# A change to a kernel

A Trainium2 kernel in raw Bass. Each change is traced through the code before it is run; then its result is given, and at the end why.

## The inputs

From the reference program:

~~~python
D_MODEL = 1024
BATCH = 1
SEQ = 256
DEPTH = 2
HEAD_DIM = 64
CONV_CH = 512
CONV_K = 3
FOX_HEADS = 8
FOX_WIDTH = FOX_HEADS * HEAD_DIM
EVEN_IN = 3 * CONV_CH + 3 * FOX_WIDTH + FOX_HEADS
Q_BLOCK = 128
NSA_GROUPS = 4
NSA_HPG = 4
NSA_HEADS = NSA_GROUPS * NSA_HPG
NSA_WIDTH = NSA_HEADS * HEAD_DIM
NSA_KV = NSA_GROUPS * HEAD_DIM
CMP_LEN = 32
CMP_STRIDE = 16
SLC_LEN = 64
SLC_TOPN = 16
WINDOW = 512
SLC_QCHUNK = 16
ODD_IN = NSA_WIDTH + 6 * NSA_KV + 3 * NSA_HEADS
REL_BUCKETS = 32
REL_MAX_DIST = 128
PEER_HEADS = 8
PEER_NKEYS = 128
PEER_EXPERTS = PEER_NKEYS * PEER_NKEYS
PEER_QDIM = 128
PEER_TOPK = 16
PEER_CHUNK = 128
N_EVEN = (DEPTH + 1) // 2
N_ODD = DEPTH // 2
EPS = 1e-6
NEG_INF = -1e30
FORCE_SCORE = 1e6
N_HEADS = D_MODEL // HEAD_DIM
SWA_Q_HEADS = N_HEADS // 2
SWA_KV_HEADS = max(1, SWA_Q_HEADS // 4)
MOBA_HEADS = N_HEADS - SWA_Q_HEADS
SWA_WIDTH = SWA_Q_HEADS * HEAD_DIM
SWA_KV_WIDTH = SWA_KV_HEADS * HEAD_DIM
MOBA_WIDTH = MOBA_HEADS * HEAD_DIM
def setup_inputs(seed=0):
    out = dict(first_inputs(seed))
    for name, value in second_inputs(seed + 1).items():
        if name != "x":
            out[name + "_2"] = value
    return out
def setup_inputs(seed=0):
    import zlib
    import numpy as np
    out = dict(_drawn_inputs(seed))
    spreads = {}
    factors = {'ada_b': 3.166,
     'even_q_g': 8.0,
     'even_k_g': 8.0,
     'odd_b_gate': 48.79,
     'odd_q_g': 8.0,
     'odd_k_g': 8.0,
     'odd_cmp_pos': 4.393,
     'ada_b_2': 2.764,
     'mix_b_in_2': 5.7,
     'attn_sinks_2': 4.736,
     'group_gain_2': 8.207,
     'rel_table': 4.234}
    for name, (base, spread) in spreads.items():
        noise = np.random.default_rng([zlib.crc32(name.encode()), seed]).standard_normal(out[name].shape)
        drawn = base * np.exp(spread * noise) if base else spread * noise
        out[name] = jnp.asarray(drawn.astype(out[name].dtype))
    for name, factor in factors.items():
        out[name] = (out[name] * factor).astype(out[name].dtype)
    return out
~~~

## The kernel

This version passes the check below. Parts that the changes do not touch are left out, as marked.

~~~python
import math
from contextlib import ExitStack
import numpy as np
import concourse.bass as bass
from concourse import mybir
F32 = mybir.dt.float32
F32R = mybir.dt.float32r
U32 = mybir.dt.uint32
ALU = mybir.AluOpType
ACT = mybir.ActivationFunctionType
AX = mybir.AxisListType
P = 128
S = 256
TT = S // P
D = 1024
KD = D // P
# ... lines 17 to 46 left out
NVEC = 30
# ... lines 48 to 74 left out
PHASES = ["mix0", "peer0", "mix1", "peer1", "ffn0", "hyb0", "ffn1", "ffn2", "hyb1", "ffn3"]
_SIZE = {"mix0": MIX0_UNITS, "mix1": MIX1_UNITS, "peer": PEER_UNITS, "ffn": FFN_UNITS, "hyb": HYB_UNITS}
def phase_units(name):
    return _SIZE[name] if name in _SIZE else _SIZE[name[:-1]]
def program(nc, xT, par, tab, vrow, cond, ada, stream, out):
    phases = PHASES
    start = {}
    units = 0
    for ph in phases:
# ... lines 84 to 89 left out
    split0, nsplit = {}, 0
    for ph in PHASES:
        split0[ph] = nsplit
        nsplit += {"p": 2 * NE - NPLAIN, "f": 3 * NF, "h": HYB_SPLIT, "m": 0}[ph[0]]
    xhi0, xlo0 = {}, {}
    xhis = xlos = 0
    for ph in PHASES:
        xhi0[ph], xlo0[ph] = xhis, xlos
# ... lines 98 to 101 left out
    for ph in PHASES[4:]:
        norm_no[ph] = k
        k += 2
    with ExitStack() as ctx:
# ... lines 106 to 117 left out
        ps = [ctx.enter_context(nc.psum_tensor(f"ps{i}", [P, 512], F32)) for i in range(8)]
        x = sb("x", [P, KD, S])
        hT = sb("hT", [P, KD, S])
        ring = sb("ring", [P, SLOTS, UNIT])
        mods = sb("mods", [P, NVEC, KD])
        prm = sb("prm", [P, NPAR])
        stat = sb("stat", [P, 2, S])
        acol = sb("acol", [P, KD])
# ... lines 126 to 204 left out
        cond_late = hT[:].rearrange("p a b -> p (a b)")[:, 0:D]
# ... lines 206 to 234 left out
        xlo = over("expert_x_low", "hT", [P, KD, S])
# ... lines 236 to 245 left out
        pq = stat
        xt = x[:].rearrange("p a b -> p (a b)").rearrange("p (t d) -> p t d", t=TT)
# ... lines 248 to 259 left out
        unit_done = sem("unit_done")
        setup_done = sem("setup_done")
        first_done = sem("first_done")
# ... lines 263 to 279 left out
        h_ready = sem("h_ready")
# ... lines 281 to 327 left out
        hx_ready = sem("hx_ready")
        hx_read = sem("hx_read")
# ... lines 330 to 366 left out
        xlo_ready = sem("xlo_ready")
# ... lines 368 to 378 left out
        def late_phase(ph):
            return PHASES.index(ph) >= 4
        def row_no(ph):
            return PHASES.index(ph) - 3
        def row_of(ph):
            return arow[:, 1 if ph.startswith("hyb") else 0, :]
        def row_arrived(ph):
            if ph.startswith("hyb"):
                return hyb_row_ready, 16 * (int(ph[-1]) + 1)
            return row_ready, 16 * (1 if ph == "peer1" else int(ph[-1]) + 2)
# ... lines 389 to 395 stand in the diff
            i = PHASES.index(ph) + 1
            return PHASES[i] if i < len(PHASES) and PHASES[i].startswith("hyb") else None
        def next_ffn(ph):
            i = phases.index(ph) + 1
            return phases[i] if i < len(phases) and phases[i].startswith("ffn") else None
        def cmp_cols(tt):
            o = (1 - tt) * P + CMP_LEN - 1
# ... lines 403 to 419 left out
        def wait_unit(pe, unit, it=0, per=0):
# ... lines 421 to 426 left out
        def parts_of(unit, n):
            if n in (split0["ffn0"] - 2, split0["ffn0"] - 1):
                return late[:, n % 2, :], low_of(unit)
            if n in (split0["ffn1"] + 2, split0["ffn2"] + 2, split0["ffn3"] + 2):
                return spare[:], low_of(unit)
            extra = late if n >= split0["ffn0"] else early
            four = n >= split0["ffn0"] or any(0 <= n - split0[ph] < DIRECT - NPLAIN for ph in ("peer0", "peer1"))
            return (extra if four and n % 4 >= 2 else whi)[:, n % 2, :], low_of(unit)
        def wait_used(eng, unit, it=0, per=0):
            eng.wait_ge(unit_done, it * per + unit + 1)
# ... lines 437 to 441 left out
        def _(sp):
# ... lines 443 to 454 left out
            with sp.Fori(1, rounds) as i:
                for s in range(SLOTS):
                    sp.wait_ge(unit_done, i * SLOTS + (s - SLOTS + 1))
                    sp.dma_start(ring[:, s], stream[i * SLOTS + s]).then_inc(loaded[s], 16)
            for u in range(rounds * SLOTS, first_late):
                sp.wait_ge(unit_done, u - SLOTS + 1)
                sp.dma_start(ring[:, u % SLOTS], stream[u]).then_inc(loaded[u % SLOTS], 16)
            rounds = (units - first_late) // LATE_SLOTS
            for k in range(min(LATE_SLOTS, units - first_late)):
                if k >= SLOTS:
                    sp.wait_ge(unit_done, first_late + k - LATE_SLOTS + 1)
                sp.dma_start(raw_of(first_late + k), stream[first_late + k]).then_inc(loaded_late[k], 16)
            if rounds > 1:
                with sp.Fori(1, rounds) as i:
                    for k in range(LATE_SLOTS):
                        sp.wait_ge(unit_done, i * LATE_SLOTS + (first_late + k - LATE_SLOTS + 1))
                        sp.dma_start(raw_of(first_late + k), stream[i * LATE_SLOTS + (first_late + k)]).then_inc(loaded_late[k], 16)
            for u in range(first_late + rounds * LATE_SLOTS, units):
                sp.wait_ge(unit_done, u - LATE_SLOTS + 1)
                sp.dma_start(raw_of(u), stream[u]).then_inc(loaded_late[(u - first_late) % LATE_SLOTS], 16)
            for tt in range(TT):
                sp.wait_ge(x_ready, KD * (len(phases) - 1) + 4 * (tt + 1))
                sp.dma_start(out[tt * P:(tt + 1) * P, :], xt[:, tt, :]).then_inc(out_done, 16)
# ... lines 478 to 484 stand in the diff
                    if h_from is not None:
                        pe.wait_ge(h_ready, h_from + kt + 1)
# ... lines 487 to 492 stand in the diff
                pe.wait_ge(wlo_ready, it * per + (n + 1))
                for kt in range(KD):
                    if x_from is not None and kt % 2 == 0:
                        pe.wait_ge(xlo_ready, x_from + kt // 2 + 1)
                    pe.matmul(out, hi[:, kt, :], xh[:, kt, :], start=(kt == 0), stop=False)
# ... lines 498 to 504 stand in the diff
                    pe.wait_ge(h_ready, h_from + kt + 1)
                    for out, (hi, lo) in zip(banks[:2], parts):
                        pe.matmul(out, hi[:, kt, :], xparts[:, 0, kt, :], start=(kt == 0), stop=False)
# ... lines 508 to 524 stand in the diff
                for tt in range(TT):
                    out = bank[:, tt * n:(tt + 1) * n]
                    for kt in range(KD):
                        mm = pe.matmul(out, hT[:, kt, tt * P:(tt + 1) * P], w[:, kt, 0:n],
                                       start=(kt == 0), stop=(kt == KD - 1 and brow is None))
                    if brow is not None:
                        mm = pe.matmul(out, ones[0:1, :], brow, start=False, stop=True)
                mm.then_inc(unit_done, 1)
            def busy(k, bank=ps[3]):
                for _ in range(k):
                    pe.matmul(bank[:, 0:P], ones, ones, start=True, stop=True)
            def sum_two(no, q):
                pe.wait_ge(sq_ready, 4 * no + q + 1)
                for kt in (2 * q, 2 * q + 1):
                    mm = pe.matmul(ps[0][:, 0:S], ones, sq[:, kt, :], start=(kt == 0), stop=(kt == KD - 1))
                if q == 3:
                    mm.then_inc(ss_ready, 1)
# ... lines 542 to 565 stand in the diff
                    toks = slice(tt * P, (tt + 1) * P)
                    for b in range(2):
                        cols = slice(b * 512, (b + 1) * 512)
                        for e, (hi, lo) in enumerate(parts):
                            for c, (part, w) in enumerate(((0, hi), (0, lo), (1, hi))):
                                if arrived and tt == b == 0:
                                    arrived(e, c)
                                mm = pe.matmul(ps[banks[tt][b]][:, :], lhs(e, part, toks), w[:, cols], start=False,
                                               stop=e == 1 and c == 2, skip_group_check=scaled)
                            if tt and b and e == 0:
                                mm.then_inc(unit_done, 1)
                        mm.then_inc(unit_done if tt and b else y_bank, 1)
# ... lines 578 to 599 left out
            def turn(g, k, inst):
                bank, pr = ps[6 + k % 2], prob[:, k % 2]
                pe.wait_ge(pn_ready, g + k + 1)
                if inst["kind"] == "cmp":
                    for tt in range(TT):
                        mm = pe.transpose(bank[0:NCMP, tt * P:(tt + 1) * P], pr[:, tt * NCMP:(tt + 1) * NCMP], ident)
                else:
                    for b in range(3):
                        mm = pe.transpose(bank[:, b * P:(b + 1) * P], pr[:, b * P:(b + 1) * P], ident)
                mm.then_inc(t_ready, 1)
# ... lines 610 to 624 left out
            def attend_pair(g, insts, before):
                for k in range(2):
                    turn(g, k, insts[k])
                for k in range(2):
                    attend(g, k, insts[k], before if k == 0 else ())
            def output(unit, first):
                for n in range(first, KD):
                    products(ps[4 + n // 2][:, (n % 2) * S:(n % 2 + 1) * S], unit + n, lambda kt: oT[:, kt, :])
            def spread(unit, n, f):
                hi, lo = parts_of(unit, n)
                pe.wait_ge(wlo_ready, n + 1)
                for tt in range(TT):
                    toks = slice(tt * P, (tt + 1) * P)
                    for c, (part, w) in enumerate(((0, hi), (0, lo), (1, hi))):
# ... lines 639 to 641 left out
                mm.then_inc(unit_done, 1)
            def spread_t(unit, n, a, it, per, first, last):
                hi, lo = parts_of(unit, n)
                pe.wait_ge(whi_ready, it * per + (n + 1))
                pe.wait_ge(ahi_ready, it * per + (a + 1))
                for tt in range(TT):
                    toks = slice(tt * P, (tt + 1) * P)
                    for c, (act_part, w) in enumerate(((ahi, hi), (ahi, lo), (alo, hi))):
# ... lines 650 to 656 left out
                mm.then_inc(unit_done, 1)
            def mix0(u):
                h = lambda kt: hT[:, kt, :]
                pe.wait_ge(ada_read, 2)
                busy(13, ps[4])
                products(ps[5][0:8, 0:S], u, h, m=8, h_from=0)
                u += 1
                for m in range(8):
                    if m >= 4:
                        pe.wait_ge(hn_out, m - 3)
                    products(ps[MIX0_BANK[m % 4]][:, 0:S], u + m, h)
# ... lines 668 to 680 left out
                def conv(c):
# ... lines 682 to 688 left out
                    products(ps[c % 2][:, 0:S], u + c, h)
# ... lines 690 to 698 left out
                for k in range(9):
# ... lines 700 to 709 left out
                    if k < 8:
                        turn(0, k, insts[k])
# ... lines 712 to 718 left out
                mm.then_inc(unit_done, 1)
                output(u, 1)
            def mix1(u):
                h = lambda kt: hT[:, kt, :]
                hn = hn0["mix1"]
                g = att0["mix1"]
                for n in range(8):
                    if n >= 4:
                        pe.wait_ge(hn_out, hn + n - 3)
                    products(ps[n % 4][:, 0:S], u + n, h, h_from=KD * norm_no_h["mix1"] if n == 0 else None)
# ... lines 729 to 773 left out
                def fill(j):
                    if j < 4:
                        if j >= 2:
                            pe.wait_ge(kv_raw, j - 1)
                        products(ps[2 + j % 2][:, 0:S], u + j, h)
# ... lines 779 to 781 left out
                    elif j < 14:
                        a, q = divmod(MIX1_COMPRESS.index(j), 4)
# ... lines 784 to 794 left out
                        mm.then_inc(unit_done, 1)
# ... lines 796 to 808 left out
                    elif j >= 20:
# ... lines 810 to 818 left out
                        if e:
                            mm.then_inc(unit_done, 1)
# ... lines 821 to 841 left out
                for k in range(49):
# ... lines 843 to 846 left out
                    if PIECE0 <= k < PIECE0 + 24:
# ... lines 848 to 853 left out
                        if j % 8 == 7:
                            pe.wait_ge(y_part, j + 1)
                            pe.sem_inc(unit_done, 2)
# ... lines 857 to 869 left out
                    if n in (4, 6):
                        sum_two(norm_no["peer1"], n // 2 - 2)
                pe.wait_ge(y_part, 32)
                pe.sem_inc(unit_done, 2)
                sum_two(norm_no["peer1"], 2)
                sum_two(norm_no["peer1"], 3)
            def hyb(ph, l, u):
# ... lines 877 to 883 stand in the diff
                products_split(ps[3][:, 0:S], u + 3, n, xparts[:, 0], xparts[:, 1], x_from=xlo0[ph])
                u, n = u + 4, n + 1
                pe.wait_ge(v_ready, 4 + 5 * l + 1)
                def out_row(j, tts):
                    hi, lo = parts_of(u + 14 + j, n + 11 + j)
                    pe.wait_ge(wlo_ready, n + 12 + j)
                    pe.wait_ge(og_low, KD * l + (2 * j + 1 if j < 4 else 2 * (j - 4) + 2))
                    for tt in tts:
                        toks = slice(tt * P, (tt + 1) * P)
                        for c, (part, w) in enumerate(((0, hi), (0, lo), (1, hi))):
# ... lines 894 to 900 left out
                    if 1 in tts:
                        mm.then_inc(unit_done, 1)
# ... lines 903 to 943 left out
                busy(15, ps[2])
            def ffn(ph, no, u):
                n = split0[ph]
                def column(c, it):
                    pe.wait_ge(ffn_h, it * 4 + (NF * no + c + 1))
                    for w in range(2):
# ... lines 950 to 956 stand in the diff
                        column(c, i)
                u, n = u + 2 * NF, n + 2 * NF
                for f in range(NF - 2):
                    pe.wait_ge(hlo_ready, NF * no + f + 1)
                    spread(u + f, n + f, f)
                pe.wait_ge(hlo_ready, NF * (no + 1))
# ... lines 963 to 966 left out
            def peer(ph, l, u):
                h = lambda kt: hT[:, kt, :]
                keys = pc("keys", l * NE, NE)
                def query(hd):
                    products(ps[hd % 2][:, 0:S], u + hd, h, h_from=KD * norm_no_h[ph] if hd == 0 else None)
# ... lines 972 to 986 left out
                n = split0[ph] - NPLAIN
                for e in range(NPLAIN):
                    pe.wait_ge(gelu_ready, NE * l + e + 1)
                    products(ps[e % 2][:, 0:S], u + e, h, freed=h_free if e == NPLAIN - 1 else None)
# ... lines 991 to 993 left out
                def expert_first(k):
                    parts = [[w.rearrange("p (k n) -> p k n", k=KD) for w in parts_of(u + k + e, n + k + e)] for e in range(2)]
                    pe.wait_ge(xhi_ready, xhi0[ph] + 4)
                    for e, (hi, lo) in enumerate(parts):
# ... lines 998 to 1000 left out
                        for kt in range(KD):
                            pe.matmul(out, hi[:, kt, :], xhi[:, kt, :], start=(kt == 0), stop=False)
                            pe.matmul(out, lo[:, kt, :], xhi[:, kt, :], start=False, stop=False)
                    for e, (hi, lo) in enumerate(parts):
                        out = ps[(k + e) % 2][:, 0:S]
                        for kt in range(KD):
                            if e == 0 and kt % 2 == 0:
                                pe.wait_ge(xlo_ready, xlo0[ph] + kt // 2 + 1)
                            mm = pe.matmul(out, hi[:, kt, :], xlo[:, kt, :], start=False, stop=(kt == KD - 1))
                        mm.then_inc(unit_done, 1)
# ... lines 1011 to 1025 left out
                for k in range(DIRECT, DIRECT + BEFORE):
                    if k == DIRECT + 2:
                        for tt in range(TT):
                            pe.wait_ge(route_ready, TT * l + tt + 1)
                            for w, out in enumerate((ps[4][:, 0:S], route_j, route_g)):
# ... lines 1031 to 1083 left out
            for ph in phases:
# ... lines 1085 to 1090 left out
                if ph == "mix0":
                    pe.wait_ge(tab_ready, 1)
                    for a, name in enumerate(("rel", "rel2")):
# ... lines 1094 to 1105 left out
                elif ph.startswith("ffn"):
                    ffn(ph, int(ph[-1]), u)
# ... lines 1108 to 1110 left out
        def _(act):
            def high(unit, n, it=0, per=0):
                hi, _ = parts_of(unit, n)
                wait_unit(act, unit, it, per)
                nc.scalar.copy(hi, raw_of(unit)).then_inc(whi_ready, 1)
# ... lines 1116 to 1118 left out
            def norm_in(no, ph):
                i = phases.index(ph)
# ... lines 1121 to 1126 left out
                nc.scalar.activation(stat[:, 0], ps[0][:, 0:S], ACT.Sqrt, bias=eps, scale=1.0 / D).then_inc(std_ready, 1)
                if ph.startswith("peer"):
                    have(ACT.Gelu_apprx_tanh)
            def shift(ph, vec):
                n = norm_no_h[ph]
                for kt in range(KD):
                    act.wait_ge(mid_ready, KD * n + kt + 1)
                    nc.scalar.activation(hT[:, kt, :], hT[:, kt, :], ACT.Identity, bias=mods[:, vec, kt:kt + 1]).then_inc(h_ready, 1)
            def turned_in(ph):
                for kt in range(KD):
                    act.wait_ge(hx_ready, KD * (PHASES.index(ph) - 4) + kt + 1)
                    out = xparts[:, 0, kt, :] if ph.startswith("ffn") else hT[:, kt, :]
                    nc.scalar.activation(out, hx(kt), ACT.Identity, bias=mods[:, vec_of(ph), kt:kt + 1],
                                         scale=acol[:, kt:kt + 1]).then_inc(h_ready, 1)
            def x_square(ph, k):
                act.wait_ge(x_ready, KD * PHASES.index(ph) + 2 * (k + 1))
                nc.scalar.activation(junk[:, k, :], piece_of(xt, k), ACT.Square, accum_out=x_sum[:, k:k + 1]).then_inc(x_squared, 1)
            def x_first_half(ph):
                act.wait_ge(x_ready, KD * PHASES.index(ph) + 4)
                nc.scalar.activation(junk[:, 0:2, :], xt[:, 0, :].rearrange("p (q n) -> p q n", q=2), ACT.Square,
# ... lines 1147 to 1149 left out
            def x_second_half(ph):
                act.drain()
                act.wait_ge(x_halved, PHASES.index(ph) - 2)
                nc.scalar.activation(x_root[:, 1:2], x_sum[:, 3:4], ACT.Sqrt, bias=x_half[:, 1:2], scale=1.0 / D).then_inc(x_rooted, 1)
            def norm_out(ph, unit_last):
                no = PHASES.index(ph) - 4
# ... lines 1156 to 1179 left out
            def next_high(ph, unit_last):
                nxt = next_ffn(ph)
                for k in range(3 if nxt else 0):
                    wait_used(act, unit_last - 3 + min(k, 1))
                    high(start[nxt] + k, split0[nxt] + k)
# ... lines 1185 to 1207 left out
            def attention(g, insts):
                exps(g, 0, insts[0])
                exps(g, 1, insts[1])
                for k, inst in enumerate(insts):
# ... lines 1212 to 1329 left out
            def hyb(ph, l, u):
                n = split0[ph]
                act.drain()
                for q in range(4):
                    nc.scalar.copy(xparts[:, 0, 2 * q:2 * q + 2, :], hT[:, 2 * q:2 * q + 2, :]).then_inc(xhi_ready, 1)
# ... lines 1335 to 1397 left out
            def ffn(ph, no, u):
                n = split0[ph]
# ... lines 1400 to 1402 left out
                def column(c, it=0, per=0, seen=0):
# ... lines 1404 to 1406 left out
                    if c == 0:
                        act.wait_ge(first_done, 2 * no + 2)
# ... lines 1409 to 1427 left out
            def peer(ph, l, u):
# ... lines 1429 to 1439 left out
                n = split0[ph] - NPLAIN
                act.wait_ge(x_saved, 16 * (l + 1))
                for q in range(4):
                    nc.scalar.copy(xhi[:, 2 * q:2 * q + 2, :], hT[:, 2 * q:2 * q + 2, :]).then_inc(xhi_ready, 1)
# ... lines 1444 to 1461 left out
                for j in range(DIRECT):
                    gelu(j)
                    if j in EXP_AFTER:
                        tt = EXP_AFTER.index(j)
# ... lines 1466 to 1507 left out
                for k in range(NE - ends, NE - 2):
# ... lines 1509 to 1512 left out
                    if l and k in (NE - 7, NE - 6):
                        act.wait_ge(x_turned, 1)
                        for e in (0, 1) if k == NE - 7 else (2, 3):
                            c = nc.scalar.copy(piece_of(xt, e), ps[e][:, :])
# ... lines 1517 to 1521 left out
                if l:
# ... lines 1523 to 1528 left out
                    high(start[nxt] + 2, split0[nxt] + 2)
# ... lines 1530 to 1537 left out
            for ph in phases:
# ... lines 1539 to 1546 left out
                if ph.startswith("ffn"):
# ... lines 1548 to 1555 left out
                elif ph.startswith("ffn"):
                    ffn(ph, int(ph[-1]), u)
# ... lines 1558 to 1563 left out
        def _(dve):
            V = nc.vector
            def low(unit, n, it=0, per=0):
                hi, lo = parts_of(unit, n)
                dve.wait_ge(whi_ready, it * per + (n + 1))
                V.tensor_tensor(out=lo, in0=raw_of(unit), in1=hi, op=ALU.subtract).then_inc(wlo_ready, 1)
            def norm_low(ph, xl, xh, freed=None):
                for q in range(4):
                    if freed is not None and q < 3:
                        dve.wait_ge(h_free, freed + q + 1)
                    elif freed is not None:
                        wait_used(dve, start[ph] + PH + NPLAIN - 1)
                    dve.wait_ge(xhi_ready, xhi0[ph] + q + 1)
                    V.tensor_tensor(out=xl[:, 2 * q:2 * q + 2, :], in0=hT[:, 2 * q:2 * q + 2, :],
                                    in1=xh[:, 2 * q:2 * q + 2, :], op=ALU.subtract).then_inc(xlo_ready, 1)
            def norm_in(ph, vec, gain):
                V.scalar_tensor_tensor(out=acol[:], in0=mods[:, vec + 1, :], scalar=1.0, in1=gain, op0=ALU.add, op1=ALU.mult)
                if ph != "mix0":
                    dve.wait_ge(std_ready, norm_no[ph] + 1)
                    V.reciprocal(stat[:, 1], stat[:, 0])
                dve.drain()
                for kt in range(KD):
                    V.scalar_tensor_tensor(out=hT[:, kt, :], in0=x[:, kt, :], scalar=acol[:, kt:kt + 1], in1=stat[:, 1],
                                           op0=ALU.mult, op1=ALU.mult).then_inc(mid_ready, 1)
            def gain_of(ph):
                vec = vec_of(ph)
                V.scalar_tensor_tensor(out=acol[:], in0=mods[:, vec + 1, :], scalar=1.0,
                                       in1=pc("pre", KD * ((norm_no[ph] - 4) // 2), KD), op0=ALU.add, op1=ALU.mult)
            def gate_columns(ph):
                hybrid = ph.startswith("hyb")
                V.scalar_tensor_tensor(out=gate_cols[:, int(hybrid)], in0=mods[:, vec_of(ph) + 2, :], scalar=1.0 if hybrid else 0.5,
                                       in1=pc("post", KD * ((norm_no[ph] - 4) // 2), KD), op0=ALU.mult,
                                       op1=ALU.mult).then_inc(gate_made, 1)
            def halved(out, sums, semaphore, count, signal, constant=EPS):
                dve.wait_ge(semaphore, count)
                V.tensor_scalar(out, sums, 1.0 / D, constant, ALU.mult, ALU.add).then_inc(signal, 1)
            def x_halved_of(ph):
                no = PHASES.index(ph) - 3
                halved(x_half[:, 1:2], x_sum[:, 2:3], x_squared, 2 * no + 1, x_halved)
            def x_scaled_of(ph, tt):
                no = PHASES.index(ph) - 3
                dve.wait_ge(x_rooted, TT * no + tt + 1)
                V.reciprocal(x_inv[:, tt:tt + 1], x_root[:, tt:tt + 1])
                dve.drain()
# ... lines 1608 to 1623 stand in the diff
                else:
                    wait_used(dve, start[ph] + phase_units(ph) - 1)
            def add_gated(ph):
                nxt = next_ffn(ph)
                low(start[nxt] + 1, split0[nxt] + 1)
                row = row_of(ph)
                dve.wait_ge(*row_arrived(ph))
# ... lines 1631 to 1636 left out
                def add(k):
                    V.tensor_tensor(out=piece_of(xt, k), in0=piece_of(xt, k), in1=piece_of(yt, k), op=ALU.add).then_inc(x_ready, 2)
                for k in range(4):
                    gated(k)
                    add(k)
# ... lines 1642 to 1644 left out
            def add_normed(ph):
                no = PHASES.index(ph) - 4
# ... lines 1647 to 1649 left out
                for k in range(2 if nxt else 0):
                    low(start[nxt] + k, split0[nxt] + k)
# ... lines 1652 to 1663 left out
                def add(k):
                    V.scalar_tensor_tensor(out=piece_of(xt, k), in0=piece_of(yt, k), scalar=y_inv[:, k // 2:k // 2 + 1],
                                           in1=piece_of(xt, k), op0=ALU.mult, op1=ALU.add).then_inc(x_ready, 2)
# ... lines 1667 to 1670 left out
                add(0)
                y_halved_of(1)
                add(1)
# ... lines 1674 to 1676 left out
                add(2)
                add(3)
# ... lines 1679 to 1685 left out
            def add_plain(ph, vec):
# ... lines 1687 to 1691 left out
                for n in range(KD):
                    if turned:
                        dve.wait_ge(y_turned, 4 * int(ph[-1]) + n // 2 + 1)
                    V.scalar_tensor_tensor(out=x[:, n, :], in0=y_of(n, 0 if turned else 4), scalar=mods[:, vec + 2, n:n + 1], in1=x[:, n, :],
                                           op0=ALU.mult, op1=ALU.add).then_inc(x_ready, 1)
# ... lines 1697 to 1704 left out
            def lowest(g, k, inst):
# ... lines 1706 to 1709 left out
                for tt in range(TT):
# ... lines 1711 to 1720 left out
                    m = V.tensor_tensor_reduce(out=neg[:, b, cols], in0=bank[:, cols], in1=bias, scale=1.0, scalar=first,
                                               op0=ALU.add, op1=ALU.min, accum_out=negm[:, b, tt:tt + 1])
                m.then_inc(neg_ready, 1)
            def normalize(g, k, inst):
                b = k % 2
                dve.wait_ge(exp_ready, g + k + 1)
                if "sink" in inst:
                    V.tensor_tensor(out=rows[:, b, :], in0=rows[:, b, :], in1=sink_e[:, b, :], op=ALU.add)
# ... lines 1729 to 1744 left out
            def ada_unit(c, k, n, cond_row):
# ... lines 1746 to 1752 left out
                V.tensor_tensor_reduce(out=w, in0=w, in1=cond_row, scale=1.0, scalar=0.0, op0=ALU.mult, op1=ALU.add,
                                       accum_out=vsum[:, c, k:k + 1]).then_inc(ada_used, 1)
            def ada_take(v, c):
                dve.drain()
                V.tensor_tensor(out=mods[:, v, :], in0=vsum[:, c, :],
                                in1=pc("adab").rearrange("p (v k) -> p v k", v=NVEC)[:, v, :], op=ALU.add).then_inc(ada_read, 1)
# ... lines 1759 to 1763 left out
            def mix0(u):
                V.memset(u_pad[:, 0:2], 0.0)
                dve.wait_ge(tab_read, 1)
                for a, name in enumerate(("mask", "mask2")):
                    m0 = TAB[name][0]
                    m = V.tensor_tensor(out=erow[0:16, a, :], in0=ps[2 + a][0:16, :], in1=tabs[0:16, m0:m0 + 512], op=ALU.add)
                m.then_inc(tab_ready, 1)
                wait_used(dve, u)
                V.tensor_scalar(ftmp[0:8, 0, :], ps[5][0:8, 0:S], pc("bf")[0:8, :], None, ALU.add)
# ... lines 1773 to 1796 left out
                V.tensor_tensor_scan(cum[0:8, :], ftmp[0:8, 2, :], ftmp[0:8, 1, :], 0.0, ALU.mult, ALU.add).then_inc(cum_ready, 1)
# ... lines 1798 to 1800 left out
                def conv_mid(r):
# ... lines 1802 to 1808 left out
                    V.scalar_tensor_tensor(out=conv_t[:, 1, :], in0=u_pad[:, 1:S + 1], scalar=wc[1], in1=conv_t[:, 0, :],
                                           op0=ALU.mult, op1=ALU.add)
                    dve.drain()
                    V.scalar_tensor_tensor(out=conv_t[:, 0, :], in0=u_pad[:, 2:S + 2], scalar=wc[2], in1=conv_t[:, 1, :],
                                           op0=ALU.mult, op1=ALU.add)
# ... lines 1814 to 1835 left out
            def mix1(u, vec):
# ... lines 1837 to 1849 left out
                V.tensor_tensor(out=gsum, in0=ps[7][:, 0:TT * 48].rearrange("p (a b) -> p a b", a=TT),
                                in1=pc("bgate").unsqueeze(1).to_broadcast([P, TT, 48]), op=ALU.add).then_inc(gate_z, 1)
                g3 = gates[:].rearrange("p t (h y) -> p t h y", y=3)
                g6 = gates[:].rearrange("p t (a f j y) -> p t a f j y", a=2, f=2, j=4)
                def lowest1(k):
# ... lines 1855 to 1862 left out
                    for tt in range(TT):
# ... lines 1864 to 1868 left out
                        m = V.tensor_tensor_reduce(out=neg3[b][:, cols], in0=bank[:, cols], in1=bias, scale=1.0, scalar=FMAX,
                                                   op0=ALU.add, op1=ALU.min, accum_out=negm3[:, b, tt:tt + 1])
# ... lines 1871 to 1884 left out
                def add_piece(j, bank):
                    n = j % KD
                    dve.wait_ge(y_part, j + 1)
                    return V.scalar_tensor_tensor(out=x[:, n, :], in0=bank[:, 0:S], scalar=mods[:, vec + 2, n:n + 1],
                                                  in1=x[:, n, :], op0=ALU.mult, op1=ALU.add)
# ... lines 1890 to 1895 left out
                for k in range(48):
# ... lines 1897 to 1906 left out
                    if k in (20, 24, 36):
                        take_pair((20, 24, 36).index(k))
# ... lines 1909 to 1915 left out
            def hyb(ph, l, u):
                bcol = prm[:, COL["mixb"][0] + 13 * l:COL["mixb"][0] + 13 * l + 13]
                def project(out, bank, col, scale):
                    V.tensor_scalar(out, bank[:, 0:S], col, scale, ALU.add, ALU.mult).then_inc(q_ready, 1)
# ... lines 1920 to 1923 left out
                n = split0[ph]
                norm_low(ph, xparts[:, 1], xparts[:, 0])
                low(u + 3, n)
                wait_used(dve, u)
                project(ks[:, 1], ps[1], bcol[:, 4:5], 1.0)
                low(u + 4, n + 1)
                wait_used(dve, u + 3)
                project(qs[:, 0], ps[3], bcol[:, 0:1], -SCALE)
                low(u + 5, n + 2)
# ... lines 1933 to 1941 left out
                for i in range(4):
# ... lines 1943 to 1949 left out
                    low(b + 2, m + 2)
# ... lines 1951 to 1962 left out
                    if i == 3:
                        low(b + 3, m + 3)
# ... lines 1965 to 1969 left out
                    if i < 3:
                        low(b + 4, m + 3)
                    for k in range(2):
                        normalize(g, k, causal[k])
                    low(b + 5 if i < 3 else b + 4, m + 4)
# ... lines 1975 to 1978 left out
                low(u + 3, n + 3)
                low(u + 4, n + 4)
# ... lines 1981 to 1986 left out
                for j in range(5, KD):
                    low(u + j, n + j)
            def ffn(ph, no, u):
                n = split0[ph]
                m = ADA_FFN + 32 * no
                for f in range(NF):
                    e = f % 2
                    g, k = u + 2 * f, n + 2 * f
                    low(g + 3, k + 3)
# ... lines 1996 to 2002 left out
                    if f == 0:
                        dve.wait_ge(first_done, 2 * no + 2)
                    V.tensor_tensor(out=hid[:, e, :], in0=ps[2 * e + 1][:, 0:S], in1=sl[:, e, :],
                                    op=ALU.mult).then_inc(ffn_h, 1)
                    low(g + 4, k + 4)
# ... lines 2008 to 2011 left out
                for f in range(NF - 2):
                    if f < NF - 3:
                        low(u + f + 3, n + f + 3)
# ... lines 2015 to 2021 left out
                    if f == 12 and ph != phases[-1]:
                        gain_of(phases[phases.index(ph) + 1])
            def peer(ph, l, u):
                u += PH
                n = split0[ph] - NPLAIN
                steps, lows = [0], [NPLAIN + POOL_LOWS]
                def step():
# ... lines 2029 to 2033 left out
                    if steps[0] >= PLAIN_STEPS and lows[0] < DIRECT + 2:
                        low(u + lows[0], n + lows[0])
# ... lines 2036 to 2041 left out
                def gates(tt):
                    dve.wait_ge(rexp_out, TT * l + tt + 1)
                    e3 = r_out[:, tt, 2, :].rearrange("p (h k) -> p h k", h=PH)
                    V.tensor_reduce(r_sum, e3, AX.X, ALU.add)
# ... lines 2046 to 2068 left out
                for tt in range(TT):
# ... lines 2070 to 2090 left out
                    for h in groups(PH, 3):
                        V.tensor_tensor(out=cand[:, h], in0=sv4[:, h, 0, :].unsqueeze(2).to_broadcast([P, TOPK, TOPK]),
                                        in1=sv4[:, h, 1, :].unsqueeze(1).to_broadcast([P, TOPK, TOPK]), op=ALU.add)
# ... lines 2094 to 2120 left out
                    for w in range(2):
                        for c in range(0, PH, 2):
# ... lines 2123 to 2132 left out
                            V.tensor_reduce(r_out[:, tt, w, k0:k0 + 2 * TOPK], eq, AX.X, ALU.add)
# ... lines 2134 to 2154 left out
                for j in range(DIRECT, DIRECT + BEFORE):
                    low(u + j + 2, n + j + 2)
# ... lines 2157 to 2169 left out
                with dve.Fori(0, SINGLE // 4) as i:
                    for e in range(4):
                        weigh(e, i, 4)
                        low(u + DIRECT + BEFORE + e + 2, n + DIRECT + BEFORE + e + 2, i, 4)
# ... lines 2174 to 2246 left out
            for ph in phases:
                vec = vec_of(ph)
# ... lines 2249 to 2270 left out
        def _(pool):
            G = nc.gpsimd
            def low(unit, n):
                hi, lo = parts_of(unit, n)
                pool.wait_ge(whi_ready, n + 1)
                G.tensor_tensor(out=lo, in0=raw_of(unit), in1=hi, op=ALU.subtract).then_inc(wlo_ready, 1)
# ... lines 2277 to 2290 left out
            def mix1():
                g = att0["mix1"]
                pool.wait_ge(x_ready, KD * phases.index("mix1"))
# ... lines 2294 to 2305 left out
                def blocks(a):
                    pool.wait_ge(kv_raw, 2 * a + 2)
                    for c in range(2):
                        src = kcv[:, 2 * a + c, :]
                        toks = bass.AP(src.tensor, src.offset, [list(src.ap[0]), [1, CMP_LEN], [16, NCMP]])
                        G.tensor_tensor(out=blk[:, a, :, c, :], in0=toks,
                                        in1=pc("pos", a * CMP_LEN, CMP_LEN).unsqueeze(2).to_broadcast([P, CMP_LEN, NCMP]),
                                        op=ALU.add).then_inc(blk_ready, 1)
# ... lines 2314 to 2323 left out
            def hyb(ph, l):
                pool.wait_ge(x_ready, KD * phases.index(ph))
                if l == 0:
                    pool.dma_start(vr[0:1, :, :, :], vrow).then_inc(vr_in, 16)
                def add_squares(r):
# ... lines 2329 to 2331 left out
                    G.tensor_tensor(out=sq[:, first, :], in0=sq[:, first, :], in1=sq[:, chunk, :], op=ALU.add).then_inc(osq_added, 1)
# ... lines 2333 to 2343 left out
            def peer(ph, l):
                pool.wait_ge(x_ready, KD * phases.index(ph))
# ... lines 2346 to 2353 left out
                parts = [gate_hi[:].bitcast(F32), gate_lo[:]]
# ... lines 2355 to 2365 left out
                pool.wait_ge(unit_done, start[ph] + PH + NE)
# ... lines 2367 to 2369 left out
                for q in range(m, m + 48):
                    if q >= m + SLOTS:
                        pool.wait_ge(ada_used, q - SLOTS + 1)
                    else:
                        pool.wait_ge(unit_done, start[ph] + PH + NE + 1 + q - m)
# ... lines 2375 to 2381 left out
            def ffn(ph, no):
                if no == 0:
                    pool.wait_ge(x_ready, KD * phases.index(ph))
# ... lines 2385 to 2424 left out
norm_no_h = {ph: i for i, ph in enumerate(PHASES)}
# ... lines 2426 to 2447 left out
def weight_stream(a):
# ... lines 2449 to 2467 left out
    def ffn(l, n):
# ... lines 2469 to 2493 left out
def packed_params(a):
# ... lines 2495 to 2510 left out
    parts = {
# ... lines 2512 to 2558 left out
~~~

## The check

Each version is built for the chip and then run in the instruction-level simulator with its race detector on. The run must end, and the outputs must be finite and agree with the reference within bounds. A version can fail by a data race, a semaphore race, a deadlock, NaN or inf, wrong values, a read of memory that it has not written, or a refusal by the build. The simulator fills memory that was never written with NaN and refuses most reads of bytes that still belong to an earlier tile.

## Change 1, to the kernel above

~~~diff
--- before.py
+++ after.py
@@ -389,7 +389,7 @@
         def piece_of(a, k):
             return a[:, k // 2, k % 2 * 512:(k % 2 + 1) * 512]
         def hx(kt):
-            return ps[4 + kt % 4][:, kt // 4 * S:(kt // 4 + 1) * S]
+            return ps[(4, 5, 6, 7, 3)[kt % 5]][:, kt // 5 * S:(kt // 5 + 1) * S]
         def banks_of(ph):
             return HYB_BANK if ph.startswith("hyb") else Y_BANK
         def next_hyb(ph):
@@ -478,7 +478,7 @@
             sp.wait_ge(out_done, 16 * TT)
         @block.tensor
         def _(pe):
-            def products(out, unit, rhs, it=0, per=0, m=P, h_from=None, freed=None):
+            def products(out, unit, rhs, it=0, per=0, m=P, h_from=None, freed=None, after=None):
                 w = slot_of(unit)
                 wait_unit(pe, unit, it, per)
                 for kt in range(KD):
@@ -487,6 +487,8 @@
                     mm = pe.matmul(out, w[:, kt, 0:m], rhs(kt), start=(kt == 0), stop=(kt == KD - 1))
                     if freed is not None and kt in (1, 3, 5):
                         mm.then_inc(freed, 1)
+                    if after:
+                        after(kt)
                 mm.then_inc(unit_done, 1)
             def products_split(out, unit, n, xh, xl, it=0, per=0, x_from=None):
                 hi, lo = (w.rearrange("p (k n) -> p k n", k=KD) for w in parts_of(unit, n))
@@ -498,7 +500,7 @@
                     pe.matmul(out, hi[:, kt, :], xl[:, kt, :], start=False, stop=False)
                     mm = pe.matmul(out, lo[:, kt, :], xh[:, kt, :], start=False, stop=(kt == KD - 1))
                 mm.then_inc(unit_done, 1)
-            def products_first(banks, unit, n, x_from, h_from):
+            def products_first(banks, unit, n, x_from, h_from, after):
                 parts = [[w.rearrange("p (k n) -> p k n", k=KD) for w in parts_of(unit + e, n + e)] for e in range(3)]
                 pe.wait_ge(wlo_ready, n + 2)
                 for kt in range(KD):
@@ -508,17 +510,18 @@
                         mm = pe.matmul(out, lo[:, kt, :], xparts[:, 0, kt, :], start=False, stop=False)
                         if kt == KD - 1:
                             mm.then_inc(unit_done, 1)
+                    after(kt)
                 pe.wait_ge(wlo_ready, n + 3)
                 out, (hi, lo) = banks[2], parts[2]
                 for kt in range(KD):
                     pe.matmul(out, hi[:, kt, :], xparts[:, 0, kt, :], start=(kt == 0), stop=False)
                     pe.matmul(out, lo[:, kt, :], xparts[:, 0, kt, :], start=False, stop=False)
-                for e, (out, (hi, lo)) in enumerate(zip(banks, parts)):
-                    for kt in range(KD):
-                        if e == 0:
-                            pe.wait_ge(xlo_ready, x_from + kt + 1)
+                for kt in range(KD):
+                    pe.wait_ge(xlo_ready, x_from + kt + 1)
+                    for e, (out, (hi, lo)) in enumerate(zip(banks, parts)):
                         mm = pe.matmul(out, hi[:, kt, :], xparts[:, 1, kt, :], start=False, stop=(kt == KD - 1))
-                    mm.then_inc(first_done if e < 2 else unit_done, 1)
+                        if kt == KD - 1:
+                            mm.then_inc(first_done if e < 2 else unit_done, 1)
             def products_t(bank, unit, n=P, it=0, per=0, brow=None):
                 w = slot_of(unit)
                 wait_unit(pe, unit, it, per)
@@ -542,24 +545,26 @@
             def sum_squares(no):
                 for q in range(4):
                     sum_two(no, q)
+            def turn_tile(tt, kt):
+                return pe.matmul(hx(kt)[:, tt * P:(tt + 1) * P], xt[:, tt, kt * P:(kt + 1) * P], stat[:, tt, 0:P],
+                                 start=True, stop=True)
             def turn_x(ph):
                 i = PHASES.index(ph)
-                ffn_before = sum(a.startswith("ffn") for a in PHASES[:i])
-                def turn(tt, kt):
-                    return pe.matmul(hx(kt)[:, tt * P:(tt + 1) * P], xt[:, tt, kt * P:(kt + 1) * P], stat[:, tt, 0:P],
-                                     start=True, stop=True)
                 pe.wait_ge(x_scaled, TT * (i - 4) + 1)
                 for kt in range(5):
-                    turn(0, kt)
+                    turn_tile(0, kt)
                 pe.wait_ge(x_scaled, TT * (i - 4) + 2)
-                for kt in range(KD):
-                    if kt >= 4:
-                        pe.wait_ge(h_ready, KD * norm_no_h[ph] + kt - 3)
-                        if ph.startswith("ffn"):
-                            pe.wait_ge(hx_read, KD * ffn_before + kt - 3)
-                    turn(1, kt).then_inc(hx_ready, 1)
+                for kt in range(5):
+                    turn_tile(1, kt).then_inc(hx_ready, 1)
                     if kt < 3:
-                        turn(0, kt + 5)
+                        turn_tile(0, kt + 5)
+            def turn_more(ph, kt):
+                i = PHASES.index(ph)
+                if kt < 3:
+                    pe.wait_ge(h_ready, KD * norm_no_h[ph] + kt + 1)
+                    if ph.startswith("ffn"):
+                        pe.wait_ge(hx_read, KD * int(ph[-1]) + kt + 1)
+                    turn_tile(1, kt + 5).then_inc(hx_ready, 1)
             def finish(unit, n, banks, lhs, arrived=None, scaled=False):
                 parts = [parts_of(unit + e, n + e) for e in range(2)]
                 for tt in range(TT):
@@ -877,7 +882,7 @@
                 h = lambda kt: hT[:, kt, :]
                 n = split0[ph]
                 q0 = 13 * l
-                products(ps[1][:, 0:S], u, h, h_from=KD * norm_no_h[ph])
+                products(ps[1][:, 0:S], u, h, h_from=KD * norm_no_h[ph], after=lambda kt: turn_more(ph, kt))
                 pe.wait_ge(vr_in, 16)
                 products_t(ps[2], u + 1, brow=vr[0:1, l, 0, :])
                 products_t(ps[0], u + 2, brow=vr[0:1, l, 1, :])
@@ -950,7 +955,8 @@
                         products_split(ps[2 * (c % 2) + w][:, 0:S], u + 2 * c + w, n + 2 * c + w,
                                        xparts[:, 0], xparts[:, 1], it, 8)
                 pe.wait_ge(ffn_h, NF * no + 2)
-                products_first([ps[w][:, 0:S] for w in range(3)], u, n, xlo0[ph], KD * norm_no_h[ph])
+                products_first([ps[w][:, 0:S] for w in range(3)], u, n, xlo0[ph], KD * norm_no_h[ph],
+                               lambda kt: turn_more(ph, kt))
                 products_split(ps[3][:, 0:S], u + 3, n + 3, xparts[:, 0], xparts[:, 1])
                 with pe.Fori(0, NF // 4) as i:
                     for c in range(2, 6):
@@ -1608,16 +1614,23 @@
                 V.tensor_scalar(stat[:, tt, 0:P], ident, x_inv[:, tt:tt + 1], None, ALU.mult).then_inc(x_scaled, 1)
             def turned_in(ph):
                 vec = vec_of(ph)
-                for q in range(4):
-                    for kt in (2 * q, 2 * q + 1):
-                        dve.wait_ge(h_ready, KD * norm_no_h[ph] + kt + 1)
-                        V.tensor_scalar(hT[:, kt, :], hx(kt), acol[:, kt:kt + 1], mods[:, vec, kt:kt + 1], ALU.mult,
-                                        ALU.add).then_inc(hx_read, 1)
-                    dve.drain()
+                def whole(kt):
+                    dve.wait_ge(h_ready, KD * norm_no_h[ph] + kt + 1)
+                    V.tensor_scalar(hT[:, kt, :], hx(kt), acol[:, kt:kt + 1], mods[:, vec, kt:kt + 1], ALU.mult,
+                                    ALU.add).then_inc(hx_read, 1)
+                def rest(q):
                     V.tensor_tensor(out=xparts[:, 1, 2 * q:2 * q + 2, :], in0=hT[:, 2 * q:2 * q + 2, :],
                                     in1=xparts[:, 0, 2 * q:2 * q + 2, :], op=ALU.subtract).then_inc(xlo_ready, 2)
-                    if q == 1:
-                        low(start[ph] + 2, split0[ph] + 2)
+                for kt in range(6):
+                    whole(kt)
+                low(start[ph] + 2, split0[ph] + 2)
+                rest(0)
+                rest(1)
+                whole(6)
+                whole(7)
+                rest(2)
+                dve.drain()
+                rest(3)
             def y_arrived(ph, k):
                 if k < 3:
                     dve.wait_ge(y_bank, 3 * row_no(ph) + k + 1)
~~~

### Trace

1. The diff, hunk by hunk.
   - `hx`: the bank changes from `4 + kt % 4` to `(4,5,6,7,3)[kt % 5]`, and the half from `kt // 4` to `kt // 5`. It touches PSUM banks 3 to 7.
   - `products`: a new `after` callback, called after each `kt` matmul.
   - `products_first`: takes `after`; the low pass is now ordered by `kt` outside and bank inside. It touches ps[0..2], `xlo_ready`, `first_done` and `unit_done`.
   - `turn_x` / `turn_more`: the second-tile turns of kt 5..7 move into the first matmuls of the phase. They touch `hx_ready`, `h_ready` and `hx_read`.
   - `hyb` and `ffn` calls: pass `turn_more`.
   - DVE `turned_in`: six `whole`, one `low`, then `rest` pieces, with one drain left. It touches `hT`, `xparts[:, 1]`, `hx_read`, `xlo_ready` and `wlo_ready`.

2. `hx` by value, with S = 256. kt 0,1,2,3,4 go to banks 4,5,6,7,3, columns 0:256. kt 5,6,7 go to banks 4,5,6, columns 256:512. Each stays within 512 fp32 columns, and no two kt share columns. The pairs sharing a bank are now (0,5), (1,6), (2,7). Before they were (0,4), (1,5), (2,6), (3,7).

3. `turn_x` on the PE queue, by hand. After the first `x_scaled`, `turn_tile(0, 0..4)` writes columns 0:128 of banks 4,5,6,7,3. After the second, the sequence is:
   - T(1,0) to bank 4 columns 128:256, `hx_ready` +1
   - T(0,5) to bank 4 columns 256:384, no wait
   - T(1,1) to bank 5, `hx_ready` +1
   - T(0,6) to bank 5 columns 256:384, no wait
   - T(1,2) to bank 6, `hx_ready` +1
   - T(0,7) to bank 6 columns 256:384, no wait
   - T(1,3) to bank 7 and T(1,4) to bank 3, each with `hx_ready` +1

4. Is T(0,5) ordered against the reader of `hx(0)`? The ACT reader runs `act.wait_ge(hx_ready, KD * (PHASES.index(ph) - 4) + kt + 1)`, then activates from `hx(kt)`. For ffn0 and kt = 0 the wait is `hx_ready >= 1`, which T(1,0) alone satisfies. From that moment ACT may read bank 4 across all 128 partitions, while PE issues T(0,5) into bank 4 on the same 128 partitions. The waits on `h_ready` and `hx_read` stand in `turn_more`, which guards only `turn_tile(1, kt + 5)`. Nothing in front of `turn_tile(0, kt + 5)` waits for ACT.

5. Do disjoint columns save it? ACT reads 0:256 and PE writes 256:384. The Trainium skill's PSUM page says a TensorE write and a ScalarE read in one bank and one 32-partition quadrant collide even at disjoint columns. It says the hardware raises an error rather than arbitrating, and that guarding must go by bank and quadrant. The disjoint columns do not close the question.

6. Did the earlier version have the same overlap? There T(0,5) went to `ps[4 + 5 % 4]` = bank 5, issued after T(1,0) and before T(1,1). Bank 5 then held `hx(1)`, which had not been announced, so ACT could not read it. T(0,6) went to bank 6 before T(1,2), and T(0,7) to bank 7 before T(1,3). T(0,4) shared bank 4 with kt 0, but it was issued before T(1,0), so its write landed before the announcement, since matmuls complete in program order. T(1,4) waited `h_ready` for kt 0. Each bank was therefore safe. The new map keeps the `kt + 5` order while its period becomes 5, so each early turn hits exactly the bank just announced.

7. The same for the other trips: `hx_ready >= 2` releases the read of bank 5 next to T(0,6), and `>= 3` releases bank 6 next to T(0,7). This repeats in all six late phases. In ffn phases DVE also reads `hx(0)`, after `h_ready` 1, and no edge from T(0,5) reaches it before T(1,1) announces. ACT could be late and miss the overlap in time, but no semaphore forces that.

8. Bank 3 as a new target. `turn_tile(0, 4)` writes ps[3] after `x_scaled`. Could an earlier reader still hold ps[3]? For peer1, ACT copies ps[0..3] into `xt` before the squares from which the scale is made, so that read precedes it. For the later phases the values of `Y_BANK` and `HYB_BANK` and some lines of the tails are left out, so this stays undecided. The next writer of ps[3] in ffn is `products_split(ps[3]...)`, after `products_first` has waited `xlo_ready` to 8; `rest(3)` follows every `whole`, and each `whole` follows the ACT read of the same kt. In hyb, `norm_low` needs the ACT copies of all of `hT`, so that is ordered too.

9. `turn_more`: for kt 0,1,2 it waits `h_ready` kt+1 and, in ffn, `hx_read` 8*no + kt + 1. `int(ph[-1])` is 0,1,2,3 for ffn0..3, equal to the old `ffn_before`. Could this deadlock? T(1,5) needs `whole(0)`, which needs `h_ready` 1, which needs T(1,0). `h_ready` 6 needs T(1,5). `products_first` waits h_ready 6 at kt = 5, after all three callbacks. `wlo_ready` n + 2 comes from `low(start + 0)` and `low(start + 1)`, which belong to the preceding phase's tail. No cycle appears. T(1,5) itself is guarded against ACT and, in ffn, against DVE.

10. `products_first` low pass: `xlo_ready` is waited once per kt, for values 1 to 8, while `rest` adds 2 each time. Each of the three banks receives its eight matmuls with stop on the last. `first_done` gets 2 and `unit_done` gets 1, as before. The banks are distinct, so their accumulation flags do not interfere.

11. DVE `turned_in`: is `rest(0)` reading `hT` too soon after `whole(1)`? Between them lie `whole(2..5)` and `low`. `rest(2)` reads kt 4 and 5, with `low` and more between. `rest(3)` reads kt 6 and 7 after `dve.drain()`. The Trainium skill's VectorE page reports that one intervening DVE op removed the stale read on trn2; whether the detector accepts this without a drain is not shown. `xparts[:, 0]` for these pieces is covered by the `h_ready` waits. `hx_read` gets 8 and `xlo_ready` gets 8 per phase. `low(start + 2)` needs the third `high`, made in `next_high` or in the end of peer.

12. Weighing. Counts agree and no cycle, refusal or unwritten read was found. The certain fault is step 4: the unguarded `turn_tile(0, kt + 5)` writes a bank that `hx_ready` has just released to ACT, first met in ffn0 on bank 4. The missing drains of step 11 would fall in the same class. The remaining doubt is whether the detector judges by ordering or by actual overlap in time; adjacent issue makes overlap likely even then. The forecast is a PSUM bank conflict, reported as a data race.

Verdict before the run: it fails with a data race (chance of passing: 17 in 100).

### Result

The version failed with a data race.

~~~text
PsumBankConflict: PSUM bank conflict (core 0): Activation READ(ps4) and the earlier PE WRITE(ps4) both use PSUM bank 4, partitions 0-31, and nothing orders them: the earlier instruction is PE instruction #11484 and engine Activation is only synchronized with PE instructions through #11483.
Prior Instruction I-4218 :  PE Matmult out=[dt.float32@ps4_set+256:[[512, 128], [1, 128]]] in=[dt.float32@stat_set:[[512, 128], [1, 128]], dt.float32@x_set+640:[[2048, 128], [1, 128]]] start_tensor_calc=True stop_tensor_calc=True tile_size=(128, 128) tile_position=(0, 0) 
Current Instruction I-10418 : ACT Activation wait:S[hx_ready]>=1 out=[dt.float32r@norm_parts_58_set:[[4096, 128], [1, 256]]] in=[dt.float32@ps4_set:[[512, 128], [1, 256]], dt.float32@mods_set+96:[[240, 128], [1, 1]], dt.float32@acol_set:[[8, 128], [1, 1]], 0] func=ActivationFunctionType.Identity  update:S[h_ready]++1
~~~

## Trying a fix

Step 4 found it. PE #11484 is `turn_tile(0, 5)`, writing `ps4_set+256`; Activation waits `hx_ready>=1`, which proves only #11483, `turn_tile(1, 0)`. Each early turn must precede the announcement of its bank, as must kt 6 and 7 in banks 5 and 6.

~~~diff
--- before.py
+++ after.py
@@ -556,7 +556,7 @@
                 pe.wait_ge(x_scaled, TT * (i - 4) + 2)
                 for kt in range(5):
-                    turn_tile(1, kt).then_inc(hx_ready, 1)
                     if kt < 3:
                         turn_tile(0, kt + 5)
+                    turn_tile(1, kt).then_inc(hx_ready, 1)
             def turn_more(ph, kt):
                 i = PHASES.index(ph)
~~~

With the swap, the increment that releases bank 4, 5 or 6 follows both PE writes there, and the next write waits in `turn_more`. Counts and columns stay; `start=True` clears bits, not the other columns' data. Two risks remain that the first fault may have hidden: bank 3 against left-out readers, and `rest(0)` to `rest(2)` reading `hT` without a drain. Several DVE instructions stand between each pair, so passing is more likely than not. Chance of passing: 72 in 100.

The patched version failed with a data race.

~~~text
RaceCondition: Single-core race (core 0)
READ(hT) without proper synchronization with prior op WRITE(hT) which is DVE instruction #2664, but this READ is only synchronized with DVE instructions through #2663.
Prior Instruction I-15693 : DVE TensorScalarPtr wait:S[h_ready]>=34 out=[dt.float32@hT_set+256:[[2048, 128], [1, 256]]] in=[dt.float32@ps5_set:[[512, 128], [1, 256]], dt.float32@acol_set+1:[[8, 128], [1, 1]], dt.float32@mods_set+97:[[240, 128], [1, 1]]] op0=AluOpType.mult reverse0=False op1=AluOpType.add reverse1=False apply_transpose=False is_tensor_scalar_addr=False is_scalar_tensor_tensor=False is_tensor_tensor_scan=False negate_second_output=False  update:S[hx_read]++1
[cut]
~~~

### A second try, on top of the first

The bank conflict is gone, so the swap cured it; the run now shows a second fault that it hid. DVE #2664, `whole(1)` with `wait:S[h_ready]>=34`, writes `hT` at `hT_set+256`. The later READ is synchronized only through #2663, `whole(0)`. The reader's text is cut, but `rest(0)` reads kt 0 and 1. `whole(5)` waits for `h_ready` 38, which needs `turn_tile(1, 5)`, which waits for `hx_read` 1: that covers `whole(0)` alone. The change removed the drain that stood before each subtraction, and intervening instructions are not synchronization. `rest(1)` and `rest(2)` likewise read kt 2 to 5 undrained. One `dve.drain()` before `rest(0)` supplies the order for all three; the one before `rest(3)` covers kt 6 and 7.

~~~diff
--- before.py
+++ after.py
@@ -1625,4 +1625,5 @@
                     whole(kt)
                 low(start[ph] + 2, split0[ph] + 2)
+                dve.drain()
                 rest(0)
                 rest(1)
~~~

The drain completes `whole(0)` to `whole(5)` before any of `rest(0)` to `rest(2)` reads `hT`, and the last drain still serves `rest(3)`. The `h_ready` waits already order the ACT writes of `xparts[:, 0]`. A drain waits only for earlier DVE work, so it adds no cycle and no count; two drains replace the original four. What remains is a third hidden fault, chiefly bank 3 against left-out readers in the later phases, which weighs less. Chance of passing: 85 in 100.

The patched version passed the check.

The pass confirms both hunks together; the run of the first try had shown the swap to cure the bank conflict. The patched version was not run on a chip. "must precede" is too strong: waiting for the readers, as `turn_more` does, also orders them. "both PE writes" are three. "before each subtraction" is false: the change kept the drain before `rest(3)`.

## Why change 1 failed

The rule comes from the message and from the Trainium skill's PSUM page: two engines in one bank and one 32-partition quadrant must be ordered, whatever the columns. Before the change, first-tile turns preceded their bank's announcement, and later second-tile turns waited for its readers. On a chip, the page says that an actual overlap raises `PSUM_COLLISION` and can give wrong read data; this version was not run there.

The second rule: a Vector instruction that reads what an earlier one wrote needs a drain or a semaphore path, and distance is not order. The drain in each pass over `q` had supplied it.

The trace in hindsight. The forecast was right. Steps 3 to 5 decided it, and step 6 names the old protection correctly. Step 8 rested partly on left-out lines, the values of `Y_BANK` and `HYB_BANK`. The first result settles the doubt of step 12 whether "the detector judges by ordering": the message says "nothing orders them". The run of the first try settles step 11's doubt whether the detector accepts the `hT` reads without a drain: it refused a read of kt 1, whose text is cut but which by the printed order is that of `rest(0)`, with `whole(2)` to `whole(5)` and `low` between. It does not show a stale read on a chip. The faults at banks 5 and 6 in step 7 follow from the printed order, but no run reported them.

To carry over. When a change remaps tiles to PSUM banks, replay the issue order and check that no write enters a bank and 32-partition quadrant already announced to another engine, even at other columns, unless it waits for that bank's readers. When it also drops drains, find for each same-engine read the drain or semaphore path that covers its write; the check does not count instructions in between.
